# A change to a kernel

A Trainium2 kernel in raw Bass. Each change is traced through the code before it is run; then its result is given, and at the end why.

## The inputs

From the reference program:

~~~python
D_MODEL = 1024
BATCH = 1
SEQ = 512
DEPTH = 1
SB_HEADS = 8
SB_HEAD_DIM = 64
SB_WIDTH = SB_HEADS * SB_HEAD_DIM
Q_BLOCK = 128
CONV_GROUPS = 8
CONV_GROUP_DIM = 64
CONV_WIDTH = CONV_GROUPS * CONV_GROUP_DIM
CONV_KSIZE = 3
N_BRANCHES = 2
N_GROUPS = 4
EXPERTS_PER_GROUP = 8
N_EXPERTS = N_GROUPS * EXPERTS_PER_GROUP
TOP_K_IN_GROUP = 2
D_EXPERT = 256
NORM_EPS = 1e-6
IN_SIZES = (SB_WIDTH, SB_WIDTH, SB_WIDTH, CONV_WIDTH, CONV_WIDTH, CONV_WIDTH, D_MODEL, D_MODEL)
IN_PROJ_WIDTH = sum(IN_SIZES)
IN_SPLITS = tuple(int(s) for s in np.cumsum(IN_SIZES)[:-1])
GRID_W = 64
CTX_LEN = 256
EPS = 1e-6
N_HEADS = 8
N_KV_HEADS = 2
HEAD_DIM = 64
AXIS_ROPE_DIM = HEAD_DIM // 2
ROPE_THETA = 10000.0
HY_DIM = D_MODEL // 2
HY_ORDER = 2
HY_SHORT = 3
HY_EMB_BANDS = 16
HY_EMB_DIM = 1 + 2 * HY_EMB_BANDS
HY_FFN = 64
HY_FAST_DECAY = 0.3
HY_SLOW_DECAY = 1.5
HY_TARGET = 1e-2
Q_DIM = N_HEADS * HEAD_DIM
KV_DIM = N_KV_HEADS * HEAD_DIM
HY_COLS = (HY_ORDER + 1) * HY_DIM
def setup_inputs(seed=0):
    out = dict(first_inputs(seed))
    for name, value in second_inputs(seed + 1).items():
        if name != "x":
            out[name + "_2"] = value
    return out
def setup_inputs(seed=0):
    import zlib
    import numpy as np
    out = dict(_drawn_inputs(seed))
    spreads = {}
    factors = {'k_norm_g': 3.023,
     'b_router_group': 3.774,
     'b_router_expert': 2.779,
     'ctx_2': 3.385,
     'ada_b_2': 2.683,
     'norm_mix_g_2': 6.455,
     'norm_ffn_g_2': 28.336,
     'q_norm_g_2': 36.821,
     'k_norm_g_2': 38.227,
     'hy_conv_b_2': 6.514,
     'hf_b1_2': 7.449,
     'hf_b2_2': 6.213,
     'hf_b3_2': 4.853,
     'hf_freq_2': 8.0,
     'final_norm_g_2': 7.887}
    for name, (base, spread) in spreads.items():
        noise = np.random.default_rng([zlib.crc32(name.encode()), seed]).standard_normal(out[name].shape)
        drawn = base * np.exp(spread * noise) if base else spread * noise
        out[name] = __import__('jax').numpy.asarray(drawn.astype(out[name].dtype))
    for name, factor in factors.items():
        out[name] = (out[name] * factor).astype(out[name].dtype)
    return out
~~~

## The kernel

This version passes the check below. Parts that the changes do not touch are left out, as marked.

~~~python
import math
import numpy as np
import concourse.bass as bass
from concourse import mybir
S = 512
D = 1024
EPS = 1e-6
BIG = 1.0e30
PCOLS = {}
_n = 0
for _name, _w in [("g1", 8), ("gf1", 8), ("qg1", 1), ("kg1", 1), ("cw", 12), ("rb", 36), ("ab", 48),
                  ("g2", 8), ("gf2", 8), ("gfin", 8), ("qg2", 1), ("kg2", 1), ("hcw", 36), ("hcb", 12),
                  ("hb1", 1), ("hb2", 1), ("hb3", 1), ("hfr", 1), ("cc", 16)]:
    PCOLS[_name] = (_n, _n + _w)
    _n += _w
PTOTAL = _n
CNAMES = ["ident", "ones", "blk", "linc", "smask", "nmask", "iota", "rot"]
class Engine:
    def __init__(self, sem):
        self.sem, self.n, self.items, self.seen = sem, 0, [], {}
    def wait(self, *toks):
        for t in toks:
            if t is None:
                continue
            if isinstance(t, list):
                self.wait(*t)
                continue
            sem, val = t
            if self.seen.get(id(sem), 0) < val:
                self.seen[id(sem)] = val
                self.items.append((None, sem, val))
    def do(self, fn, *after, sig=True):
        self.wait(*after)
        if not sig:
            self.items.append((fn, None, 0))
            return None
        self.n += 1
        self.items.append((fn, self.sem, 1))
        return (self.sem, self.n)
    def last(self):
        return (self.sem, self.n) if self.n else None
    def run(self, eng):
        for fn, sem, val in self.items:
            if fn is None:
                eng.wait_ge(sem, val)
            else:
                ins = fn()
                if sem is not None:
                    ins.then_inc(sem, val)
class Counter:
    def __init__(self, sem):
        self.sem, self.n = sem, 0
class Place:
    def __init__(self, ap, sem=None):
        self.ap, self.free, self.counter = ap, [], Counter(sem)
class Pool:
    def __init__(self, places):
        self.q = list(places)
    def get(self):
        return self.q.pop(0)
    def put(self, place, *toks):
        place.free = list(toks)
        self.q.append(place)
def program(nc, A, out):
    f32 = mybir.dt.float32
    u32 = mybir.dt.uint32
    ALU = mybir.AluOpType
    ACT = mybir.ActivationFunctionType
    AX = mybir.AxisListType
    from contextlib import ExitStack
    ctx = ExitStack()
    with ctx:
        def sb(name, cols, dt=f32):
            return ctx.enter_context(nc.sbuf_tensor(name, [128, cols], dt))
        def sem(name):
            return ctx.enter_context(nc.semaphore(name))
        def dsem(name):
            return Counter(sem(name))
        v, a, t = nc.vector, nc.scalar, nc.tensor
        PE, DVE, SC, GP, SP = (Engine(sem(n)) for n in ("s_pe", "s_dve", "s_act", "s_pool", "s_sp"))
        def dma(queue, eng, counter, dst, src, *after):
            counter.n += 16
            sem_ = counter.sem
            queue.wait(*after)
            queue.items.append((lambda: eng.dma_start(dst, src), sem_, 16))
            return (sem_, counter.n)
        def dma_call(queue, counter, call, *after):
            counter.n += 16
            queue.wait(*after)
            queue.items.append((call, counter.sem, 16))
            return (counter.sem, counter.n)
        X = sb("X", 8 * S)[:, :].rearrange("p (k n) -> p k n", k=8)
        H = sb("H", 8 * S)[:, :].rearrange("p (k n) -> p k n", k=8)
        NSLOT = 4
        slots = Pool([Place(sb(f"W{i}", 4096)[:, :], sem(f"s_w{i}")) for i in range(NSLOT)])
        NA = 46
        arena = sb("arena", NA * S)
        TMP = sb("tmp", 5 * S)
        CST = sb("cst", len(CNAMES) * 128)
        PAR = sb("par", PTOTAL)
        MODS = sb("mods", 136)
        TID = sb("tid", 4, u32)
        banks = Pool([Place(ctx.enter_context(nc.psum_tensor(f"P{i}", [128, 512], f32))[:, :]) for i in range(8)])
        Wd = nc.dram_tensor("w_scratch", [8, 128, 128 * 64], f32).ap()
        NT = 39
        Hd = nc.dram_tensor("h_rows", [S, D], f32).ap()
        Ld = nc.dram_tensor("slot_list", [128 * NT, 1], u32).ap()
        Yd = nc.dram_tensor("y_rows", [128 * NT, D], f32).ap()
        def reg(at, n):
            assert at + n <= NA
            return arena[:, at * S:(at + n) * S]
        def tiles(at, n):
            return reg(at, n).rearrange("p (k n) -> p k n", k=n)
        def cst(name):
            i = CNAMES.index(name)
            return CST[:, i * 128:(i + 1) * 128]
        def par(name, i=None):
            lo, hi = PCOLS[name]
            return PAR[:, lo:hi] if i is None else PAR[:, lo + i:lo + i + 1]
        ident, ones, blk = cst("ident"), cst("ones"), cst("blk")
        tmp = [TMP[:, i * S:(i + 1) * S] for i in range(5)]
        def tt(out_, in0, in1, op, *after):
            return DVE.do(lambda: v.tensor_tensor(out=out_, in0=in0, in1=in1, op=op), *after)
        def ts(out_, in0, s1, s2, op0, op1, *after):
            if op1 is None:
                return DVE.do(lambda: v.tensor_scalar(out=out_, in0=in0, scalar1=s1, scalar2=None, op0=op0), *after)
            return DVE.do(lambda: v.tensor_scalar(out=out_, in0=in0, scalar1=s1, scalar2=s2, op0=op0, op1=op1), *after)
        def stt(out_, in0, s, in1, op0, op1, *after):
            return DVE.do(lambda: v.scalar_tensor_tensor(out=out_, in0=in0, scalar=s, in1=in1, op0=op0, op1=op1), *after)
        def vcopy(out_, in_, *after):
            return DVE.do(lambda: v.tensor_copy(out_, in_), *after)
        def act(out_, in_, fn, *after, bias=None, scale=None, acc=None):
            kw = {}
            if bias is not None:
                kw["bias"] = bias
            if scale is not None:
                kw["scale"] = scale
            if acc is not None:
                kw["accum_out"] = acc
            return SC.do(lambda: a.activation(out_, in_, fn, **kw), *after)
        def mms(out_, pairs, *after, start=True, stop=True):
            PE.wait(*after)
            n = len(pairs)
            tok = None
            for i, (l, r) in enumerate(pairs):
                st, sp = start and i == 0, stop and i == n - 1
                tok = PE.do(lambda l=l, r=r, st=st, sp=sp: t.matmul(out_, l, r, start=st, stop=sp), sig=i == n - 1)
            return tok
        def transpose(out_, in_, *after, sig=True):
            return PE.do(lambda: t.transpose(out_, in_, ident), *after, sig=sig)
        MUL, ADD, SUB = ALU.mult, ALU.add, ALU.subtract
        def load(pieces, *after):
            s = slots.get()
            tok = None
            for lo, hi, view, src in pieces:
                dst = s.ap[:, lo:hi]
                if view:
                    dst = view(dst)
                tok = dma(SP, nc.sync, s.counter, dst, src, s.free, *after)
            s.ready = tok
            return s
        k8 = lambda ap: ap.rearrange("p (k n) -> p k n", k=8)
        k4 = lambda ap: ap.rearrange("p (k n) -> p k n", k=4)
        k2 = lambda ap: ap.rearrange("p (k n) -> p k n", k=2)
        def load_cols(w, lo, hi):
            n = hi - lo
            return load([(0, 8 * n, k8, w[:, lo:hi].rearrange("(k p) n -> p k n", p=128))])
        def load_half(w):
            return load([(0, 4096, k4, w.rearrange("(k p) n -> p k n", p=128))])
# ... lines 170 to 173 left out
        t_x = dma(SP, nc.sync, d_x, X, A["x"].rearrange("(k p) n -> p k n", p=128))
        for e in (PE, DVE, SC, GP):
            e.wait(t_c, t_p)
        last_r = [None]
        def factor(srcs, lhs, inv, n, *after):
            b = banks.get()
            PE.wait(b.free)
            sq_free = factor_sq
            tok = None
# ... lines 183 to 199 left out
        def norm(src, gain, *after):
            r, tr = factor([src[:, k, :] for k in range(8)], ones, 1.0 / D, S, *after)
            toks = []
            for k in range(8):
                toks.append(stt(H[:, k, :], src[:, k, :], gain(k), r, MUL, MUL, tr))
            last_r[0] = toks[-1]
            return toks[-1]
        def proj(slot, c, h_tok, width=512):
            b = banks.get()
            w = slot.ap[:, 0:8 * width].rearrange("p (k n) -> p k n", k=8)
            tok = mms(b.ap, [(w[:, k, c * 128:(c + 1) * 128], H[:, k, :]) for k in range(8)], b.free, slot.ready, h_tok)
            return b, tok
        def drain(gen):
            for _ in gen:
                pass
        def mix(*gens):
            gens = list(gens)
            while gens:
                for g in list(gens):
                    try:
                        next(g)
                    except StopIteration:
                        gens.remove(g)
        t_h = norm(X, lambda k: par("g1", k), t_x)
        Q, K, V, AT = tiles(0, 4), tiles(4, 4), tiles(8, 4), tiles(12, 4)
        CB, CC, CU = tiles(16, 4), tiles(20, 4), tiles(24, 4)
        GA, GB = tiles(28, 8), tiles(36, 8)
        w_in = A["w_in"]
        def head_norm(dst, b, tok, gain):
            t0 = act(dst, b.ap, ACT.Copy, tok)
            r, tr = factor([dst], blk, 1.0 / 64, S, t0)
            banks.put(b, t0)
            t1 = stt(dst, dst, gain, r, MUL, MUL, tr)
            last_r[0] = t1
            return t1
# ... lines 235 to 253 left out
        OFF = [0, 512, 896, 1152]
        ZB = [reg(36, 10)[:, 0:1280], reg(36, 10)[:, 1280:2560]]
        EB = [reg(36, 10)[:, 2560:3840], reg(36, 10)[:, 3840:5120]]
# ... lines 257 to 259 left out
        def attention():
            for h in range(8):
                j, po = h // 2, 64 * (h % 2)
                Z, E = ZB[h % 2], EB[h % 2]
# ... lines 264 to 280 left out
                for i in range(4):
                    n = 512 - 128 * i
                    b = banks.get()
                    PE.wait(b.free, t5)
                    for jj in range(i, 4):
                        l = cst("linc") if jj == i else ones
# ... lines 287 to 297 left out
                b = banks.get()
                PE.wait(b.free, te, t_v)
                for i in range(4):
                    tok = PE.do(lambda i=i, b=b, Z=Z, h=h, po=po: t.matmul(
# ... lines 302 to 342 left out
        t_gb = [None] * 8
        def gates(dst, w, lo, toks, *after):
            for half in range(2):
                s = load_cols(w, lo + half * 512, lo + half * 512 + 512)
                for c in range(4):
                    b, tok = proj(s, c, t_h)
                    i = half * 4 + c
                    toks[i] = act(dst[:, i, :], b.ap, ACT.Sigmoid, tok, *after)
                    banks.put(b, toks[i])
                    yield
                slots.put(s, tok)
# ... lines 354 to 369 left out
        def out_proj(w, M, t_m, add):
            for half in range(2):
                s = load_cols(w, half * 512, half * 512 + 512)
                wv = k8(s.ap)
                for c in range(4):
                    b = banks.get()
                    tok = mms(b.ap, [(wv[:, k, c * 128:(c + 1) * 128], M[:, k, :]) for k in range(8)], b.free, s.ready, t_m)
                    t1 = add(half * 4 + c, b, tok)
                    banks.put(b, t1)
                slots.put(s, tok)
            return t1
        t_x = out_proj(A["w_out"], GA, t_m, lambda c, b, tok: tt(X[:, c, :], X[:, c, :], b.ap, ADD, tok))
        MOD, SCC = MODS[:, 0:96].rearrange("p (k n) -> p k n", n=2), MODS[:, 96:112].rearrange("p (k n) -> p k n", n=2)
        G2, GF2 = MODS[:, 112:128], MODS[:, 128:136]
        t_g2 = None
        def ada():
            nonlocal t_g2
            t_sc = act(SCC, par("cc").rearrange("p (k n) -> p k n", n=2), ACT.Silu)
            b = banks.get()
            PE.wait(b.free, t_sc)
            for i in range(12):
                s = load_cols(A["ada_w"], i * 512, i * 512 + 512)
# ... lines 392 to 403 left out
        t_h = norm(X, lambda k: par("gf1", k), t_x)
        base = [0]
        scr = reg(0, 8)
        def small(n):
            base[0] += n
            return scr[:, base[0] - n:base[0]]
        WR = small(8 * 36).rearrange("p (k n) -> p k n", k=8)
# ... lines 411 to 416 left out
        LG = small(4 * 36).rearrange("p (k n) -> p k n", k=4)
# ... lines 418 to 421 left out
        t1 = DVE.do(lambda: v.memset(L8, -BIG), t_lg)
# ... lines 423 to 425 left out
        UI = small(32).bitcast(u32).rearrange("p (k n) -> p k n", k=4)
        UJ = small(32).bitcast(u32).rearrange("p (k n) -> p k n", k=4)
        iota = cst("iota")
        R4 = range(4)
        def each(f, *after):
            return [f(q) for q in R4]
# ... lines 432 to 453 left out
        OHK = [small(128).rearrange("p (k n) -> p k n", k=4) for _ in range(2)]
        tko = []
        for kk, src in ((0, J8f[:, :, 0:1]), (1, J8f[:, :, 1:2])):
# ... lines 457 to 464 left out
        WK = small(8).rearrange("p (k q) -> p k q", k=2)
        twk = [tt(WK[:, kk, :], ND[:, :, 3 + kk], SM[:, :, 1], MUL, tgw, th) for kk in range(2)]
        MI = small(128).rearrange("p (k n) -> p k n", k=4)
        tmi = tt(MI, OHK[0], OHK[1], ADD, tkk)
        b = banks.get()
        PE.wait(b.free)
        for q in R4:
            mms(b.ap[:, q * 32:(q + 1) * 32], [(ones, MI[:, qq, :]) for qq in range(q)] + [(cst("smask"), MI[:, q, :])], tmi)
        tok = mms(b.ap[:, 128:160], [(ones, MI[:, qq, :]) for qq in R4])
        RK, NE = small(128).rearrange("p (k n) -> p k n", k=4), small(32)
        OVF, CUM, AA, SL, TL, PO, IX = small(32), small(32), *(small(128).rearrange("p (k n) -> p k n", k=4) for _ in range(5))
        t1 = vcopy(RK, b.ap[:, 0:128].rearrange("p (k n) -> p k n", k=4), tok)
        t2 = vcopy(NE, b.ap[:, 128:160], tok)
        banks.put(b, t1, t2)
        t3 = ts(OVF, NE, 128.5, None, ALU.is_gt, None, t2)
        t3 = stt(OVF, NE, 256.5, OVF, ALU.is_gt, ADD, t3)
        t3 = stt(OVF, NE, 384.5, OVF, ALU.is_gt, ADD, t3)
        t4 = DVE.do(lambda: v.tensor_tensor_scan(out=CUM, data0=ones[:, 0:32], data1=OVF, initial=0.0, op0=MUL, op1=ADD), t3)
        EI = small(7 * 32).rearrange("p (o n) -> p o n", o=7)
        EF, EU = small(8), small(8).bitcast(u32)
# ... lines 485 to 493 left out
        t9 = tt(CUM, CUM, OVF, SUB, t5)
        t9 = stt(CUM, CUM, 31.0, iota[:, 0:32], ADD, SUB, t9)
        t9 = tt(TL, AA, CUM.unsqueeze(1).broadcast_to([128, 4, 32]), ADD, t9)
        t9 = tt(TL, TL, IX, MUL, t9, t7)
        t9 = tt(TL, TL, iota[:, 0:32].unsqueeze(1).broadcast_to([128, 4, 32]), ADD, t9)
        t10 = stt(PO, TL, 128.0, SL, MUL, ADD, t9, t8)
        t11 = stt(IX, SL, float(NT), TL, MUL, ADD, t9)
        PF, PU = small(16), small(16).bitcast(u32)
        tmpk = AA
        tl = t11
        for n_, (kk, src) in enumerate(((0, PO), (1, PO), (0, IX), (1, IX))):
# ... lines 505 to 507 left out
        LST = small(40).bitcast(u32)[:, 0:NT]
        d_l, d_g, d_sc = dsem("d_l"), dsem("d_g"), dsem("d_sc")
        t_z = DVE.do(lambda: v.memset(LST, 0), t_pu)
        t_z = dma(GP, nc.gpsimd, d_l, Ld.rearrange("(p n) o -> p (n o)", p=128), LST, t_z)
        GP.wait(t_z, t_tid)
        for n_ in range(8):
            kk, q = n_ // 4, n_ % 4
# ... lines 515 to 519 left out
        HT = tiles(8, 8).rearrange("p (q c) n -> p q (c n)", q=4)
        d_ht = dsem("d_ht")
        for q in R4:
            tcp = []
            for c in range(2):
                b = banks.get()
                PE.wait(b.free)
                for i in range(4):
                    tok = transpose(b.ap[:, i * 128:(i + 1) * 128], H[:, 4 * c + i, q * 128:(q + 1) * 128], t_h, sig=i == 3)
# ... lines 529 to 532 left out
        GX = Pool([Place(reg(16 + 2 * i, 2), sem(f"s_gx{i}")) for i in range(3)])
        XTP = Pool([Place(reg(22 + 2 * i, 2).rearrange("p (k n) -> p k n", k=8)) for i in range(2)])
        SGP = Pool([Place(reg(26 + i, 1)) for i in range(2)])
        AVP = Pool([Place(reg(28 + i, 1)[:, 0:256].rearrange("p (k n) -> p k n", k=2)) for i in range(2)])
        YSP = Pool([Place(reg(30 + 2 * i, 2), sem(f"s_ys{i}")) for i in range(3)])
        eid = {}
        def expert(name, e):
            if e < 32:
                return lambda: A[name][e]
            return lambda: A[name][bass.ds(eid[e], 1)].rearrange("a d f -> (a d) f")
        def load_expert(i):
            if i >= 32:
                SP.wait(t_ei)
                def read():
                    eid[i] = nc.sync.value_load(EU[0:1, i - 32:i - 31], min_val=0, max_val=31)
                SP.items.append((read, None, 0))
            s = slots.get()
            for lo, name in ((0, "w_gate"), (256, "w_up")):
                src = expert(name, i)
                s.ready = dma_call(SP, s.counter, lambda s=s, lo=lo, src=src: nc.sync.dma_start(
                    k8(s.ap)[:, :, lo:lo + 256], src().rearrange("(k p) n -> p k n", p=128)), s.free)
            return s
        def load_down(i):
            s = slots.get()
            n = 2 if i < 31 else 1
            for j in range(n):
                src = expert("w_down", i + j)
                s.ready = dma_call(SP, s.counter, lambda s=s, j=j, src=src: nc.sync.dma_start(
                    s.ap[:, 2048 * j:2048 * j + 2048].rearrange("p (k n) -> p k n", k=2), src().rearrange("(k p) n -> p k n", p=128)), s.free)
            return s
        def tile_in(i):
# ... lines 564 to 569 left out
            for c in range(2):
                b = banks.get()
                PE.wait(b.free, tg)
                for k in range(4):
                    tok = transpose(b.ap[:, k * 128:(k + 1) * 128], g.ap[:, (4 * c + k) * 128:(4 * c + k + 1) * 128], sig=k == 3)
# ... lines 575 to 582 left out
        def tile_up(i, x, ready):
            s = load_expert(i)
            w = k8(s.ap)
            b = banks.get()
            tok = mms(b.ap, [(x.ap[:, k, :], w[:, k, :]) for k in range(8)], b.free, s.ready, ready)
            slots.put(s, tok)
            XTP.put(x, tok)
            g = SGP.get()
            t1 = act(g.ap[:, 0:256], b.ap[:, 0:256], ACT.Silu, tok, g.free)
            t2 = tt(g.ap[:, 256:512], g.ap[:, 0:256], b.ap[:, 256:512], MUL, t1, g.free)
            banks.put(b, t2)
            return g, t2
        def tile_mid(g, t2):
            b = banks.get()
            PE.wait(b.free, t2)
            for k in range(2):
                tok = transpose(b.ap[:, k * 128:(k + 1) * 128], g.ap[:, 256 + k * 128:384 + k * 128], sig=k == 1)
            SGP.put(g, tok)
            av = AVP.get()
            t3 = vcopy(av.ap, b.ap[:, 0:256].rearrange("p (k n) -> p k n", k=2), tok, av.free)
            banks.put(b, t3)
            return av, t3
# ... lines 605 to 637 left out
        for q in R4:
# ... lines 639 to 646 left out
            for c in range(2):
                b = banks.get()
                PE.wait(b.free, t2)
                for k in range(4):
                    tok = transpose(b.ap[:, k * 128:(k + 1) * 128], g0.ap[:, (4 * c + k) * 128:(4 * c + k + 1) * 128], sig=k == 3)
# ... lines 652 to 655 left out
        def modulated(src, dst, n, gain, shift, *after):
            r, tr = factor([src[:, k, :] for k in range(8)], ones, 1.0 / D, n, *after)
            for k in range(8):
                t1 = stt(dst[:, k, :], src[:, k, :], gain(k), r, MUL, MUL, tr)
                t2 = ts(dst[:, k, :], dst[:, k, :], shift(k), None, ADD, None, t1)
            last_r[0] = t1
            return t2
        t_h = modulated(X, H, S, lambda k: G2[:, k:k + 1], lambda k: MOD[:, k, 0:1], t_x, t_g2)
        CX = reg(1, 4).rearrange("p (k n) -> p k n", k=8)
        HC = reg(5, 4).rearrange("p (k n) -> p k n", k=8)
# ... lines 666 to 669 left out
        KK = reg(9, 2)[:, 0:768]
        VV = reg(11, 2)[:, 0:768].rearrange("p (k n) -> p k n", n=128)
        QQ = tiles(13, 4)
        COS, SIN = reg(17, 1), reg(18, 1)
# ... lines 674 to 695 left out
        tok = mms(b.ap, [(w[:, k, 0:128], H[:, k, :]) for k in range(8)], b.free, s.ready, t_h)
        t_k1 = head_norm2(KK[:, 0:512], b, tok, 512, par("kg2", 0), True)
        b = banks.get()
        tok = mms(b.ap[:, 0:256], [(w[:, k, 0:128], HC[:, k, :]) for k in range(8)], b.free, t_hc)
# ... lines 700 to 702 left out
        b2 = banks.get()
        PE.wait(b.free, b2.free)
        for c in range(4):
            tok = mms(b.ap[:, c * 128:(c + 1) * 128], [(H[:, k, c * 128:(c + 1) * 128], w[:, k, 128:256]) for k in range(8)])
# ... lines 707 to 709 left out
        t1 = act(VV[:, 0:4, :], b.ap.rearrange("p (k n) -> p k n", n=128), ACT.Copy, tok)
# ... lines 711 to 720 left out
        PR = [reg(5, 2)[:, 0:768], reg(7, 2)[:, 0:768]]
        PT = reg(19, 6).rearrange("p (k n) -> p k n", k=6)
        STT = reg(25, 1)
        t_a2 = [None] * 8
        def attention2():
# ... lines 726 to 728 left out
            for j in range(4):
                for g in range(2):
# ... lines 731 to 733 left out
                    for q in range(4):
# ... lines 735 to 738 left out
                        ba, bb = banks.get(), banks.get()
                        PE.wait(ba.free, bb.free)
                        t0 = mms(ba.ap, [(lq, KK[po:po + 64, 0:512])], t_qq[j], t_kk)
                        t1 = mms(bb.ap[:, 0:256], [(lq, KK[po:po + 64, 512:768])])
# ... lines 743 to 754 left out
                        ba, bb = banks.get(), banks.get()
                        PE.wait(ba.free, bb.free, m6)
                        for i in range(6):
                            o = (ba, bb)[i // 4].ap[:, (i % 4) * 128:(i % 4) * 128 + 128]
# ... lines 759 to 771 left out
        KF = tiles(26, 18)
        SB_, DB_ = tiles(10, 4), tiles(14, 4)
        DEC = None
        drain(attention2())
        PE_att = t_a2
        HM = reg(5, 1)
        FW = reg(19, 7)
        ZF, FW1, FW2, FW3, FW4, SKB = FW[:, 0:512], FW[:, 512:576], FW[:, 576:640], FW[:, 640:704], FW[:, 768:2816], FW[:, 2816 - 256:3584]
        SKB = reg(8, 2)
# ... lines 781 to 789 left out
        FC, FS = k4(s_f1.ap[:, 0:2048]), k4(s_f1.ap[:, 2048:4096])
        FST, DEC = k4(s_f2.ap[:, 0:2048]), k4(s_f2.ap[:, 2048:4096])
        MAGIC = 12582912.0
# ... lines 793 to 795 left out
        src, tok_s = ZF[0:33, :], t_f
# ... lines 797 to 816 left out
        for o in range(2):
# ... lines 818 to 831 left out
            b = banks.get()
            PE.wait(b.free)
            nn = 0
            for c in range(4):
# ... lines 836 to 885 left out
        UT, YC, YS = tiles(18, 4), tiles(5, 4), tiles(22, 4)
        def short(dst, c, tile, b, tok, *after):
            w = lambda j: par("hcw", j * 12 + c)
            raw = tmp[c % 2]
            t0 = act(raw, b.ap, ACT.Copy, tok, factor_sq[c % 2])
            banks.put(b, t0)
            t1 = ts(dst, raw, w(1), par("hcb", c), MUL, ADD, t0, *after)
            t2 = stt(dst[:, 1:S], raw[:, 0:S - 1], w(0), dst[:, 1:S], MUL, ADD, t1)
            t3 = stt(dst[:, 0:S - 1], raw[:, 1:S], w(2), dst[:, 0:S - 1], MUL, ADD, t2)
            factor_sq[c % 2] = t3
            return t3
        def hy_part(dst, i, *after):
            s = load_cols(w2, i * 512, i * 512 + 512)
            toks = []
            for c in range(4):
                b, tok = proj(s, c, t_h)
                toks.append(short(dst[:, c, :], i * 4 + c, c, b, tok, *after))
            slots.put(s, tok)
            return toks
        def to_tokens(dst, src, ready, *after):
            toks = []
            for q in range(4):
                b = banks.get()
                PE.wait(b.free, ready)
                for c in range(4):
                    tok = transpose(b.ap[:, c * 128:(c + 1) * 128], src[:, c, q * 128:(q + 1) * 128], sig=c == 3)
                toks.append(act(dst[:, q, :], b.ap, ACT.Copy, tok, *after))
                banks.put(b, toks[-1])
            return toks, tok
# ... lines 915 to 951 left out
        HY = X1
# ... lines 953 to 967 left out
        t_x = out_proj(A["w_out_2"], GA2, t_m,
                       lambda c, b, tok: stt(X[:, c, :], b.ap, MOD[:, 16 + c, 0:1], X[:, c, :], MUL, ADD, tok))
        t_h = modulated(X, H, S, lambda k: GF2[:, k:k + 1], lambda k: MOD[:, 24 + k, 0:1], t_x)
        QP = tiles(1, 16)
# ... lines 972 to 976 left out
                t_qp[i * 4 + c] = act(QP[:, i * 4 + c, :], b.ap, ACT.Copy, tok, t_x)
                banks.put(b, t_qp[i * 4 + c])
            slots.put(s, tok)
        s_key = load([(0, 2048, None, A["keys"])])
        KEY = s_key.ap[:, 0:2048].rearrange("p (i n) -> p i n", i=16)
        SC1, SC2 = reg(17, 4).rearrange("p (i n) -> p i n", i=16), reg(21, 4).rearrange("p (i n) -> p i n", i=16)
        CD1, CD2 = reg(25, 4).rearrange("p (h k j) -> p h k j", h=8, k=16), reg(29, 4).rearrange("p (h k j) -> p h k j", h=8, k=16)
        EQ = reg(33, 4).rearrange("p (h k j) -> p h k j", h=8, k=16)
        SMALL = reg(37, 6)
        VAL = SMALL[:, 0:256].rearrange("p (i k) -> p i k", i=16)
        IDX = SMALL[:, 256:512].bitcast(u32).rearrange("p (i k) -> p i k", i=16)
        IDF = SMALL[:, 512:768].rearrange("p (i k) -> p i k", i=16)
        BST = SMALL[:, 768:896].rearrange("p (h k) -> p h k", h=8)
        POS = SMALL[:, 896:1024].bitcast(u32).rearrange("p (h k) -> p h k", h=8)
        PHI = SMALL[:, 1024:1152].bitcast(u32).rearrange("p (h k) -> p h k", h=8)
        PLO = SMALL[:, 1152:1280].bitcast(u32).rearrange("p (h k) -> p h k", h=8)
        PHF = SMALL[:, 1280:1408].rearrange("p (h k) -> p h k", h=8)
        PLF = SMALL[:, 1408:1536].rearrange("p (h k) -> p h k", h=8)
        I1 = SMALL[:, 1536:1664].rearrange("p (h k) -> p h k", h=8)
        I2 = SMALL[:, 1664:1792].rearrange("p (h k) -> p h k", h=8)
        GW = SMALL[:, 1792:1920].rearrange("p (h k) -> p h k", h=8)
        GS = SMALL[:, 1920:1928]
        GR = SMALL[:, 1928:1936]
        I1T, I2T, GT = reg(43, 1), reg(44, 1), reg(45, 1)
        IT = [(I1, I1T), (I2, I2T), (GW, GT)]
        iota16 = iota[:, 0:16].unsqueeze(1).broadcast_to([128, 128, 16])
        t_it = []
        t_s_free = t_tr_free = None
        for q in range(4):
            t_sc = []
            for g in range(4):
                b = banks.get()
                PE.wait(b.free, s_key.ready)
                for i in range(4):
                    ii = g * 4 + i
                    tok = mms(b.ap[:, i * 128:(i + 1) * 128], [(QP[:, ii, q * 128:(q + 1) * 128], KEY[:, ii, :])], t_qp[ii])
                t_sc.append(act(SC1[:, g * 4:g * 4 + 4, :], b.ap.rearrange("p (i n) -> p i n", i=4), ACT.Copy, tok, t_s_free))
                banks.put(b, t_sc[-1])
            def top16(n, src, alt, val, idx, ready, *after):
                ta = [DVE.do(lambda i=i: v.max(val(i)[:, 0:8], src(i)), ready, *after) for i in range(n)]
                tb = [DVE.do(lambda i=i: v.max_index(idx(i)[:, 0:8], val(i)[:, 0:8], src(i)), ta[i]) for i in range(n)]
                tr = [DVE.do(lambda i=i: v.match_replace(alt(i), val(i)[:, 0:8], src(i), -3.0e38), ta[i]) for i in range(n)]
                ta = [DVE.do(lambda i=i: v.max(val(i)[:, 8:16], alt(i)), tr[i]) for i in range(n)]
                tb2 = [DVE.do(lambda i=i: v.max_index(idx(i)[:, 8:16], val(i)[:, 8:16], alt(i)), ta[i]) for i in range(n)]
                return tb2[-1]
            DVE.wait(DVE.last())
            t1 = top16(16, lambda i: SC1[:, i, :], lambda i: SC2[:, i, :], lambda i: VAL[:, i, :], lambda i: IDX[:, i, :], t_sc)
            t_s_free = t1
# ... lines 1025 to 1050 left out
            u5 = tt(GW, GW, GR.unsqueeze(2).broadcast_to([128, 8, 16]), MUL, u4)
            b = banks.get()
            PE.wait(b.free, t9, u5)
            for i, (src, dst) in enumerate(IT):
                tok = transpose(b.ap[:, i * 128:(i + 1) * 128], src.rearrange("p h k -> p (h k)"), sig=i == 2)
            t_tr_free = tok
            for i, (src, dst) in enumerate(IT):
                t_it.append(act(dst[:, q * 128:(q + 1) * 128], b.ap[:, i * 128:(i + 1) * 128], ACT.Copy, tok, t_x))
            banks.put(b, t_it[-1])
        slots.put(s_key, tok)
        WS = [reg(1, 16), reg(17, 16)]
        OH = reg(33, 8).rearrange("p (r s n) -> p r s n", r=16, s=2)
        oh_free = [None] * 4
        ws_free = [None, None]
        d_ws = [dsem("d_ws0"), dsem("d_ws1")]
        t_w = []
        for tb_ in range(8):
            wv = WS[tb_ % 2].rearrange("p (i t) -> p i t", t=64)
            for g in range(16):
                r0 = (g % 4) * 4
                toks = []
                for i in range(4):
                    n = tb_ * 64 + g * 4 + i
                    o2, o1 = OH[:, r0 + i, 0, :], OH[:, r0 + i, 1, :]
                    ts(o2, iota, I2T[:, n:n + 1], None, ALU.is_equal, None, t_it, oh_free[g % 4], t_tr_free)
                    toks.append(ts(o1, iota, I1T[:, n:n + 1], GT[:, n:n + 1], ALU.is_equal, MUL))
                b = banks.get()
                PE.wait(b.free, toks)
                for i in range(4):
                    tok = mms(b.ap[:, i * 128:(i + 1) * 128], [(OH[:, r0 + i, 0, :], OH[:, r0 + i, 1, :])])
                oh_free[g % 4] = tok
                t1 = act(wv[:, :, g * 4:g * 4 + 4].rearrange("p i t -> p t i"), b.ap.rearrange("p (t i) -> p t i", t=4), ACT.Copy,
                         tok, ws_free[tb_ % 2])
                banks.put(b, t1)
            ws_free[tb_ % 2] = dma(SC, nc.scalar, d_ws[tb_ % 2], Wd[tb_], WS[tb_ % 2], t1)
            t_w = [ws_free[0], ws_free[1]]
        Y = tiles(1, 8)
        GE = [tiles(9, 4), tiles(13, 4)]
        wring = Pool([Place(reg(17 + 4 * i, 4), sem(f"s_wr{i}")) for i in range(3)])
        for p_ in wring.q:
            p_.free = [t_w, tok]
        ge_free = [None, None]
        t_yy = [None] * 8
        def peer_up(c):
            s = load([(0, 4096, k8, A["u"][c])])
            wr = wring.get()
            wt = dma(SP, nc.sync, wr.counter, wr.ap.rearrange("p (b i) -> p b i", b=8),
                     Wd.rearrange("b p (c i) -> c p b i", c=32)[c], wr.free, t_w)
            ww = wr.ap.rearrange("p (b i t) -> p i b t", b=8, i=4)
            w = k8(s.ap)
            ge = GE[c % 2]
            toks = []
            for i in range(4):
                b = banks.get()
                tok = mms(b.ap, [(w[:, k, i * 128:(i + 1) * 128], H[:, k, :]) for k in range(8)], b.free, s.ready, t_h)
                t1 = act(ge[:, i, :], b.ap, ACT.Gelu_apprx_tanh, tok, ge_free[c % 2], t_w)
                banks.put(b, t1)
                g3 = ge[:, i, :].rearrange("p (b t) -> p b t", b=8)
                toks.append(tt(g3, g3, ww[:, i, :, :], MUL, t1, wt))
            slots.put(s, tok)
            wring.put(wr, toks[-1])
            return toks
        def peer_down(c, ready):
            s = load([(0, 4096, k4, A["v"][c * 512:(c + 1) * 512, :].rearrange("(k p) n -> p k n", p=128))])
            w = k4(s.ap)
            for d in range(8):
                b = banks.get()
                tok = mms(b.ap, [(w[:, k, d * 128:(d + 1) * 128], GE[c % 2][:, k, :]) for k in range(4)], b.free, s.ready, ready)
                if c == 0:
                    t_yy[d] = vcopy(Y[:, d, :], b.ap, tok, t_w)
                else:
                    t_yy[d] = tt(Y[:, d, :], Y[:, d, :], b.ap, ADD, tok, t_yy[d])
                banks.put(b, t_yy[d])
            ge_free[c % 2] = tok
            slots.put(s, tok)
        ready = peer_up(0)
        for c in range(32):
            nxt = peer_up(c + 1) if c < 31 else None
            peer_down(c, ready)
            ready = nxt
        for d in range(8):
            t_x = stt(X[:, d, :], Y[:, d, :], MOD[:, 40 + d, 0:1], X[:, d, :], MUL, ADD, t_yy[d])
        PE.wait(t_x)
        t_h = norm(X, lambda k: par("gfin", k), t_x, PE.last())
        t_o = dma(SP, nc.sync, d_o, out.rearrange("(k p) n -> p k n", p=128), H, t_h)
        SP.wait(t_o)
        block = ctx.enter_context(nc.Block())
        @block.sync
        def _(eng):
            SP.run(eng)
        @block.gpsimd
        def _(eng):
            GP.run(eng)
        @block.scalar
        def _(eng):
            SC.run(eng)
        @block.vector
        def _(eng):
            DVE.run(eng)
        @block.tensor
        def _(eng):
            PE.run(eng)
# ... lines 1153 to 1190 left out
def layout(I):
    c = np.ascontiguousarray
    def cols(x):
        return np.asarray(x).reshape(-1, 128).T
    def twice(x):
        return np.concatenate([x, x]).reshape(128, 1)
    def pad(x):
        return np.concatenate([x, x]).reshape(128, 1)
# ... lines 1199 to 1212 left out
    w_in_2 = np.concatenate([w2[:, 768:2304], qc, w2[:, 2304:4352], w2[:, 512:768]], axis=1)
    wa = I["w_attn_out_2"][0].reshape(2, 4, 64, D).transpose(1, 0, 2, 3).reshape(512, D)
    keys = np.stack([I["peer_keys1_2"][0], I["peer_keys2_2"][0]], axis=1)
    u = I["peer_u_2"][0].reshape(32, 512, 8, 128).transpose(0, 3, 2, 1)
    skip = np.broadcast_to(I["hy_skip_2"][0].reshape(1, 1024), (128, 1024))
    out = {
        "params": c(params), "x": c(I["x"][0].T), "ctx": c(I["ctx_2"][0].T),
# ... lines 1220 to 1229 left out
def kernel(**inputs):
# ... lines 1231 to 1235 left out
    feeds, A = {}, {}
    for name, x in arrays.items():
        feeds[f"in_{name}"] = x
        A[name] = nc.dram_tensor(f"in_{name}", x.shape, mybir.dt.from_np(x.dtype), kind="ExternalInput").ap()
    if "u" in A:
        A["u"] = A["u"]
    out = nc.dram_tensor("out_0", (D, S), mybir.dt.float32, kind="ExternalOutput").ap()
    program(nc, A, out)
    r = run_bass_kernel_spmd(nc, [feeds], core_ids=[0])
    return np.ascontiguousarray(r.results[0]["out_0"].T)[None]
~~~

## The check

Each version is built for the chip and then run in the instruction-level simulator with its race detector on. The run must end, and the outputs must be finite and agree with the reference within bounds. A version can fail by a data race, a semaphore race, a deadlock, NaN or inf, wrong values, a read of memory that it has not written, or a refusal by the build. The simulator fills memory that was never written with NaN and refuses most reads of bytes that still belong to an earlier tile.

## Change 1, to the kernel above

~~~diff
--- before.py
+++ after.py
@@ -64,14 +64,17 @@
 def program(nc, A, out):
     f32 = mybir.dt.float32
     u32 = mybir.dt.uint32
+    bf16 = mybir.dt.bfloat16
+    f32r = mybir.dt.float32r
     ALU = mybir.AluOpType
     ACT = mybir.ActivationFunctionType
     AX = mybir.AxisListType
     from contextlib import ExitStack
     ctx = ExitStack()
     with ctx:
-        def sb(name, cols, dt=f32):
-            return ctx.enter_context(nc.sbuf_tensor(name, [128, cols], dt))
+        def sb(name, cols, dt=f32, stack=None, side=None):
+            return (stack or ctx).enter_context(nc.sbuf_tensor(name, [128, cols], dt, side=side))
+        early, ring = ExitStack(), ExitStack()
         def sem(name):
             return ctx.enter_context(nc.semaphore(name))
         def dsem(name):
@@ -92,16 +95,16 @@
         X = sb("X", 8 * S)[:, :].rearrange("p (k n) -> p k n", k=8)
         H = sb("H", 8 * S)[:, :].rearrange("p (k n) -> p k n", k=8)
         NSLOT = 4
-        slots = Pool([Place(sb(f"W{i}", 4096)[:, :], sem(f"s_w{i}")) for i in range(NSLOT)])
+        slots = Pool([Place(sb(f"W{i}", 4096, f32, ring, "right")[:, :], sem(f"s_w{i}")) for i in range(NSLOT)])
         NA = 46
-        arena = sb("arena", NA * S)
         TMP = sb("tmp", 5 * S)
         CST = sb("cst", len(CNAMES) * 128)
         PAR = sb("par", PTOTAL)
         MODS = sb("mods", 136)
         TID = sb("tid", 4, u32)
+        arena = sb("arena", NA * S, f32, early)
         banks = Pool([Place(ctx.enter_context(nc.psum_tensor(f"P{i}", [128, 512], f32))[:, :]) for i in range(8)])
-        Wd = nc.dram_tensor("w_scratch", [8, 128, 128 * 64], f32).ap()
+        Wd = nc.dram_tensor("w_scratch", [16, 128, 128 * 32], f32).ap()
         NT = 39
         Hd = nc.dram_tensor("h_rows", [S, D], f32).ap()
         Ld = nc.dram_tensor("slot_list", [128 * NT, 1], u32).ap()
@@ -149,6 +152,11 @@
         def transpose(out_, in_, *after, sig=True):
             return PE.do(lambda: t.transpose(out_, in_, ident), *after, sig=sig)
         MUL, ADD, SUB = ALU.mult, ALU.add, ALU.subtract
+        def split(hi, lo, x, *after):
+            t1 = act(hi, x, ACT.Copy, *after)
+            return tt(lo, x, hi.bitcast(f32), SUB, t1)
+        def three(wh, wl, xh, xl):
+            return [(wh, xh), (wh, xl), (wl, xh)]
         def load(pieces, *after):
             s = slots.get()
             tok = None
@@ -977,8 +985,15 @@
                 t_qp[i * 4 + c] = act(QP[:, i * 4 + c, :], b.ap, ACT.Copy, tok, t_x)
                 banks.put(b, t_qp[i * 4 + c])
             slots.put(s, tok)
-        s_key = load([(0, 2048, None, A["keys"])])
-        KEY = s_key.ap[:, 0:2048].rearrange("p (i n) -> p i n", i=16)
+        KEY = TMP[:, 0:2048].rearrange("p (i n) -> p i n", i=16)
+        t_key = dma(SP, nc.sync, dsem("d_key"), KEY, A["keys"].rearrange("p (i n) -> p i n", i=16), t_h, DVE.last(), PE.last())
+        t_ring = PE.last()
+        ring.close()
+        HR = [sb(f"hr{i}", 8 * S, f32r, None, "right")[:, :].rearrange("p (k n) -> p k n", k=8) for i in range(2)]
+        raw = Pool([Place(sb(f"raw{i}", 2048, f32, None, "right")[:, :], sem(f"s_rw{i}")) for i in range(3)])
+        for p_ in raw.q:
+            p_.free = [t_ring]
+        t_hr = [split(HR[0][:, k, :], HR[1][:, k, :], H[:, k, :], t_ring, t_h) for k in range(8)]
         SC1, SC2 = reg(17, 4).rearrange("p (i n) -> p i n", i=16), reg(21, 4).rearrange("p (i n) -> p i n", i=16)
         CD1, CD2 = reg(25, 4).rearrange("p (h k j) -> p h k j", h=8, k=16), reg(29, 4).rearrange("p (h k j) -> p h k j", h=8, k=16)
         EQ = reg(33, 4).rearrange("p (h k j) -> p h k j", h=8, k=16)
@@ -997,8 +1012,9 @@
         GW = SMALL[:, 1792:1920].rearrange("p (h k) -> p h k", h=8)
         GS = SMALL[:, 1920:1928]
         GR = SMALL[:, 1928:1936]
-        I1T, I2T, GT = reg(43, 1), reg(44, 1), reg(45, 1)
-        IT = [(I1, I1T), (I2, I2T), (GW, GT)]
+        I1T, I2T = (reg(43, 1).bitcast(bf16)[:, i * 512:(i + 1) * 512] for i in range(2))
+        GT = [reg(44, 2).bitcast(bf16)[:, i * 512:(i + 1) * 512] for i in range(3)]
+        IT = [I1, I2, GW]
         iota16 = iota[:, 0:16].unsqueeze(1).broadcast_to([128, 128, 16])
         t_it = []
         t_s_free = t_tr_free = None
@@ -1006,7 +1022,7 @@
             t_sc = []
             for g in range(4):
                 b = banks.get()
-                PE.wait(b.free, s_key.ready)
+                PE.wait(b.free, t_key)
                 for i in range(4):
                     ii = g * 4 + i
                     tok = mms(b.ap[:, i * 128:(i + 1) * 128], [(QP[:, ii, q * 128:(q + 1) * 128], KEY[:, ii, :])], t_qp[ii])
@@ -1051,78 +1067,111 @@
             u5 = tt(GW, GW, GR.unsqueeze(2).broadcast_to([128, 8, 16]), MUL, u4)
             b = banks.get()
             PE.wait(b.free, t9, u5)
-            for i, (src, dst) in enumerate(IT):
+            for i, src in enumerate(IT):
                 tok = transpose(b.ap[:, i * 128:(i + 1) * 128], src.rearrange("p h k -> p (h k)"), sig=i == 2)
             t_tr_free = tok
-            for i, (src, dst) in enumerate(IT):
-                t_it.append(act(dst[:, q * 128:(q + 1) * 128], b.ap[:, i * 128:(i + 1) * 128], ACT.Copy, tok, t_x))
-            banks.put(b, t_it[-1])
-        slots.put(s_key, tok)
-        WS = [reg(1, 16), reg(17, 16)]
-        OH = reg(33, 8).rearrange("p (r s n) -> p r s n", r=16, s=2)
-        oh_free = [None] * 4
+            qs = slice(q * 128, (q + 1) * 128)
+            t_it.append(act(I1T[:, qs], b.ap[:, 0:128], ACT.Copy, tok, t_x))
+            t_it.append(act(I2T[:, qs], b.ap[:, 128:256], ACT.Copy, tok))
+            rest = EQ[:, 0:1, 0:8, :].rearrange("p h k j -> p (h k j)")
+            w1 = vcopy(GT[0][:, qs], b.ap[:, 256:384], tok, t9)
+            w2_ = tt(rest, b.ap[:, 256:384], GT[0][:, qs], SUB, w1)
+            w3 = vcopy(GT[1][:, qs], rest, w2_)
+            w4 = tt(rest, rest, GT[1][:, qs], SUB, w3)
+            t_it.append(vcopy(GT[2][:, qs], rest, w4))
+            banks.put(b, t_it[-1], t_it[-2], w2_)
+        WS = [reg(1, 8), reg(9, 8)]
+        OB = [[reg(17 + 10 * r, 10).bitcast(bf16)[:, 2048 * i:2048 * i + 2048].rearrange("p (i t) -> p i t", t=16) for i in range(5)]
+              for r in range(2)]
+        IOX = reg(37, 2).bitcast(bf16)[:, 0:2048].rearrange("p (i t) -> p i t", t=16)
+        t_iox = vcopy(IOX, iota.unsqueeze(2).broadcast_to([128, 128, 16]), t_it, DVE.last())
+        ob_free = [None, None]
         ws_free = [None, None]
         d_ws = [dsem("d_ws0"), dsem("d_ws1")]
-        t_w = []
-        for tb_ in range(8):
-            wv = WS[tb_ % 2].rearrange("p (i t) -> p i t", t=64)
-            for g in range(16):
-                r0 = (g % 4) * 4
-                toks = []
+        for g in range(32):
+            tb_, wv = g // 2, WS[(g // 2) % 2].rearrange("p (i t) -> p i t", t=32)
+            o2, o1, oa, ob, oc = OB[g % 2]
+            ns = slice(g * 16, g * 16 + 16)
+            rows = lambda ap: ap[:, ns].unsqueeze(1).broadcast_to([128, 128, 16])
+            c1 = tt(o2, IOX, rows(I2T), ALU.is_equal, t_iox, t_it, ob_free[g % 2])
+            c2 = tt(o1, IOX, rows(I1T), ALU.is_equal)
+            c3 = [tt(x, o1, rows(GT[i]), MUL, c2) for i, x in enumerate((oa, ob, oc))]
+            for f in range(4):
+                b = banks.get()
+                PE.wait(b.free, c1, c3)
                 for i in range(4):
-                    n = tb_ * 64 + g * 4 + i
-                    o2, o1 = OH[:, r0 + i, 0, :], OH[:, r0 + i, 1, :]
-                    ts(o2, iota, I2T[:, n:n + 1], None, ALU.is_equal, None, t_it, oh_free[g % 4], t_tr_free)
-                    toks.append(ts(o1, iota, I1T[:, n:n + 1], GT[:, n:n + 1], ALU.is_equal, MUL))
-                b = banks.get()
-                PE.wait(b.free, toks)
-                for i in range(4):
-                    tok = mms(b.ap[:, i * 128:(i + 1) * 128], [(OH[:, r0 + i, 0, :], OH[:, r0 + i, 1, :])])
-                oh_free[g % 4] = tok
-                t1 = act(wv[:, :, g * 4:g * 4 + 4].rearrange("p i t -> p t i"), b.ap.rearrange("p (t i) -> p t i", t=4), ACT.Copy,
+                    n = f * 4 + i
+                    tok = mms(b.ap[:, i * 128:(i + 1) * 128], [(o2[:, :, n], x[:, :, n]) for x in (oa, ob, oc)])
+                h0 = (g % 2) * 16 + f * 4
+                t1 = act(wv[:, :, h0:h0 + 4].rearrange("p i t -> p t i"), b.ap.rearrange("p (t i) -> p t i", t=4), ACT.Copy,
                          tok, ws_free[tb_ % 2])
                 banks.put(b, t1)
-            ws_free[tb_ % 2] = dma(SC, nc.scalar, d_ws[tb_ % 2], Wd[tb_], WS[tb_ % 2], t1)
-            t_w = [ws_free[0], ws_free[1]]
-        Y = tiles(1, 8)
-        GE = [tiles(9, 4), tiles(13, 4)]
-        wring = Pool([Place(reg(17 + 4 * i, 4), sem(f"s_wr{i}")) for i in range(3)])
-        for p_ in wring.q:
-            p_.free = [t_w, tok]
+            ob_free[g % 2] = tok
+            if g % 2:
+                ws_free[tb_ % 2] = dma(SC, nc.scalar, d_ws[tb_ % 2], Wd[tb_], WS[tb_ % 2], t1)
+        t_w = [ws_free[0], ws_free[1], tok, t1, c3[-1]]
+        early.close()
+        GE = [[sb(f"ge{i}{p}", 4 * S, f32r)[:, :].rearrange("p (k n) -> p k n", k=4) for p in range(2)] for i in range(2)]
+        parts = Pool([Place([sb(f"part{i}{p}", 2048, f32r)[:, :] for p in range(2)]) for i in range(2)])
+        Y = sb("y", 8 * S)[:, :].rearrange("p (k n) -> p k n", k=8)
+        wring = Pool([Place(sb(f"wr{i}", 4 * S)[:, :], sem(f"s_wr{i}")) for i in range(2)])
+        GTMP = [sb(f"gt{i}", S)[:, :] for i in range(2)]
+        for p_ in wring.q + parts.q:
+            p_.free = [t_w]
         ge_free = [None, None]
+        gt_free = [None, None]
         t_yy = [None] * 8
+        def load_split(src, k):
+            r = raw.get()
+            tok = dma(SP, nc.sync, r.counter, r.ap.rearrange("p (k n) -> p k n", k=k), src, r.free)
+            s = parts.get()
+            s.ready = split(s.ap[0], s.ap[1], r.ap, tok, s.free)
+            raw.put(r, s.ready)
+            return s, [x.rearrange("p (k n) -> p k n", k=k) for x in s.ap]
         def peer_up(c):
-            s = load([(0, 4096, k8, A["u"][c])])
             wr = wring.get()
-            wt = dma(SP, nc.sync, wr.counter, wr.ap.rearrange("p (b i) -> p b i", b=8),
+            wt = dma(SP, nc.sync, wr.counter, wr.ap.rearrange("p (b i) -> p b i", b=16),
                      Wd.rearrange("b p (c i) -> c p b i", c=32)[c], wr.free, t_w)
-            ww = wr.ap.rearrange("p (b i t) -> p i b t", b=8, i=4)
-            w = k8(s.ap)
-            ge = GE[c % 2]
+            ww = wr.ap.rearrange("p (b i t) -> p i b t", b=16, i=4)
+            gh, gl = GE[c % 2]
             toks = []
-            for i in range(4):
-                b = banks.get()
-                tok = mms(b.ap, [(w[:, k, i * 128:(i + 1) * 128], H[:, k, :]) for k in range(8)], b.free, s.ready, t_h)
-                t1 = act(ge[:, i, :], b.ap, ACT.Gelu_apprx_tanh, tok, ge_free[c % 2], t_w)
-                banks.put(b, t1)
-                g3 = ge[:, i, :].rearrange("p (b t) -> p b t", b=8)
-                toks.append(tt(g3, g3, ww[:, i, :, :], MUL, t1, wt))
-            slots.put(s, tok)
-            wring.put(wr, toks[-1])
+            for half in range(2):
+                s, (wh, wl) = load_split(A["u"][2 * c + half], 8)
+                for j in range(2):
+                    i = 2 * half + j
+                    b = banks.get()
+                    js = slice(j * 128, (j + 1) * 128)
+                    tok = mms(b.ap, [p for k in range(8) for p in three(wh[:, k, js], wl[:, k, js], HR[0][:, k, :], HR[1][:, k, :])],
+                              b.free, s.ready, t_hr)
+                    g = GTMP[i % 2]
+                    t1 = act(g, b.ap, ACT.Gelu_apprx_tanh, tok, gt_free[i % 2], t_w)
+                    banks.put(b, t1)
+                    g3 = g.rearrange("p (b t) -> p b t", b=16)
+                    t2 = tt(g3, g3, ww[:, i, :, :], MUL, t1, wt)
+                    t3 = split(gh[:, i, :], gl[:, i, :], g, t2, ge_free[c % 2])
+                    gt_free[i % 2] = t3
+                    toks.append(t3)
+                parts.put(s, tok)
+            wring.put(wr, t2)
             return toks
         def peer_down(c, ready):
-            s = load([(0, 4096, k4, A["v"][c * 512:(c + 1) * 512, :].rearrange("(k p) n -> p k n", p=128))])
-            w = k4(s.ap)
-            for d in range(8):
-                b = banks.get()
-                tok = mms(b.ap, [(w[:, k, d * 128:(d + 1) * 128], GE[c % 2][:, k, :]) for k in range(4)], b.free, s.ready, ready)
-                if c == 0:
-                    t_yy[d] = vcopy(Y[:, d, :], b.ap, tok, t_w)
-                else:
-                    t_yy[d] = tt(Y[:, d, :], Y[:, d, :], b.ap, ADD, tok, t_yy[d])
-                banks.put(b, t_yy[d])
+            gh, gl = GE[c % 2]
+            vs = A["v"][c * 512:(c + 1) * 512, :].rearrange("(k p) n -> p k n", p=128)
+            for half in range(2):
+                s, (wh, wl) = load_split(vs[:, :, half * 512:half * 512 + 512], 4)
+                for j in range(4):
+                    d = half * 4 + j
+                    b = banks.get()
+                    js = slice(j * 128, (j + 1) * 128)
+                    tok = mms(b.ap, [p for k in range(4) for p in three(wh[:, k, js], wl[:, k, js], gh[:, k, :], gl[:, k, :])],
+                              b.free, s.ready, ready)
+                    if c == 0:
+                        t_yy[d] = vcopy(Y[:, d, :], b.ap, tok, t_w)
+                    else:
+                        t_yy[d] = tt(Y[:, d, :], Y[:, d, :], b.ap, ADD, tok, t_yy[d])
+                    banks.put(b, t_yy[d])
+                parts.put(s, tok)
             ge_free[c % 2] = tok
-            slots.put(s, tok)
         ready = peer_up(0)
         for c in range(32):
             nxt = peer_up(c + 1) if c < 31 else None
@@ -1213,7 +1262,7 @@
     w_in_2 = np.concatenate([w2[:, 768:2304], qc, w2[:, 2304:4352], w2[:, 512:768]], axis=1)
     wa = I["w_attn_out_2"][0].reshape(2, 4, 64, D).transpose(1, 0, 2, 3).reshape(512, D)
     keys = np.stack([I["peer_keys1_2"][0], I["peer_keys2_2"][0]], axis=1)
-    u = I["peer_u_2"][0].reshape(32, 512, 8, 128).transpose(0, 3, 2, 1)
+    u = I["peer_u_2"][0].reshape(64, 256, 8, 128).transpose(0, 3, 2, 1)
     skip = np.broadcast_to(I["hy_skip_2"][0].reshape(1, 1024), (128, 1024))
     out = {
         "params": c(params), "x": c(I["x"][0].T), "ctx": c(I["ctx_2"][0].T),
@@ -1237,8 +1286,6 @@
     for name, x in arrays.items():
         feeds[f"in_{name}"] = x
         A[name] = nc.dram_tensor(f"in_{name}", x.shape, mybir.dt.from_np(x.dtype), kind="ExternalInput").ap()
-    if "u" in A:
-        A["u"] = A["u"]
     out = nc.dram_tensor("out_0", (D, S), mybir.dt.float32, kind="ExternalOutput").ap()
     program(nc, A, out)
     r = run_bass_kernel_spmd(nc, [feeds], core_ids=[0])
~~~

### Trace

1. The diff in order.
 - `sb` gains `stack` and `side`. The W ring moves to the right side under `ring`, and the arena is allocated last under `early`.
 - `Wd` becomes [16,128,4096].
 - `split` and `three` are new.
 - KEY moves to `TMP[:, 0:2048]` with `d_key`. The ring closes, then HR (2 x 4096 f32r) and raw (3 x 2048) are allocated.
 - I1T, I2T and GT become bf16 in regions 43-45. IT becomes a plain list.
 - The evacuation of the transposed bank is divided between ACT and DVE, with `rest` in EQ.
 - One-hots are built 16 tokens at a time in OB, from IOX. WS shrinks to 8 regions each.
 - The arena closes. GE, parts, Y, wring and GTMP are newly allocated.
 - `peer_up` and `peer_down` use halves and f32r triples.
 - `u` becomes 64 blocks of 256. A no-op line goes.

2. Space, in bytes per partition.
 - Left side before the arena: X and H 32768, TMP 10240, CST 4096, PAR 208 x 4 = 832, MODS 544, TID 16, together 48496.
 - With the arena (94208) and the ring (65536) the total is 208240.
 - After both closes: GE 32768, parts 32768, Y 16384, wring 16384, GTMP 4096, together 102400. Right side: HR 32768 plus raw 24576 = 57344. The total is again 208240.
 - The Trainium skill's SBUF page gives about 208 KiB usable, 212992. It fits.

3. Does HR or raw overwrite a W slot in use? `t_ring = PE.last()` is taken after the q projection. Its four 512-column loads take the four slots in turn, each waiting on that slot's `free`, and PE waits each `s.ready`. The splits carry `t_ring, t_h`, and `p_.free = [t_ring]` holds the raw DMAs. Lines 972-976 are left out, but the printed tail shows the puts.

4. Does KEY in TMP meet an older user? The DMA waits `t_h, DVE.last(), PE.last()`, and `t_h` ends the `modulated` chain that reads `r`. PE waits `t_key` before the scores. At the end `norm(X, ..., t_x, PE.last())` comes after every KEY read. The body of `factor` is partly left out; the printed call passes those tokens.

5. bf16 regions. Region 43 holds 1024 bf16, I1T and I2T at 512 each; 44-45 hold 2048, of which GT uses 1536. OB[0] spans 17-26 and OB[1] 27-36, each 10240 bf16 = 5 x 2048. IOX is 37-38. PE reads I1, I2 and GW from SMALL columns 1536-1919, region 40, outside IOX. `t_iox` waits `t_it, DVE.last()`, so the DVE users of SC, CD and EQ have finished.

6. One transposed bank, q = 0. PE fills columns 0-383 of `b`, and `tok` signals. Then
 `t_it.append(act(I1T[:, qs], b.ap[:, 0:128], ACT.Copy, tok, t_x))`, and I2T from 128:256 on ACT;
 `w1 = vcopy(GT[0][:, qs], b.ap[:, 256:384], tok, t9)` on DVE, then `w2_ = tt(rest, b.ap[:, 256:384], GT[0][:, qs], SUB, w1)`.
 Does anything order the ACT reads against the DVE reads? ACT waits `tok` and the old `t_x`. DVE waits `tok` and `t9`; `t9` was already waited by PE before the transposes. Neither waits on the other. Both are released by the same `tok`, on all 128 partitions of the same 2 KiB bank.
 The removed loop read all three parts on ACT alone, so this pairing is new.
 The Trainium skill's PSUM page states that any two different engines among TensorE, ScalarE and VectorE on one bank and quadrant at once raise PSUM_COLLISION, ScalarE read with VectorE read included, and disjoint columns included. The pair recurs for q = 1, 2 and 3. `banks.put(b, t_it[-1], t_it[-2], w2_)` protects only the next owner of the bank.

7. Values of the three-part gate. w2_ waits w1, w3 waits w2_, w4 waits w3, and the last copy waits w4. `rest` is 1 x 8 x 16 = 128 columns of EQ. The next q begins with `DVE.wait(DVE.last())`, so EQ is not overwritten early. Only one DVE input is in PSUM, and the narrow outputs go to SBUF. Sound.

8. One-hots, g = 0, 15, 31. tb_ = 0, 7, 15; h0 runs 0-12 for even g and 16-28 for odd g. c1 carries `ob_free`; c2 and c3 follow on the same queue, and c3 waits c2. PE waits c1 and c3. Each of the four column groups finishes its three matmuls before the next `start=True`, so clearing the bank's bits loses no open sum. The WS write follows PE's `tok`, after PE's QP reads, and waits `ws_free[tb_ % 2]`, so each `d_ws` has one DMA in flight.

9. Layout of Wd. A write is `(i t)` with t = 32. A read chunk is 128 columns = 4 i x 32 t, and b = 16 gives 2048 columns, matching `ww` and `g3`. A token is b*32 + t. `u[2c+half]` is [128,8,256], and i = 2*half + j gives expert (2c+half)*256 + j*128. The v halves are [128,4,512]. All indices agree.

10. Reuse of the arena's bytes. `t_w` gathers both WS DMAs, the last PE `tok`, ACT `t1` and DVE `c3[-1]`. Parts and wring carry it in `free`; GTMP's activation and Y's copy wait on it directly. GE is written after the GTMP chain.

11. Peer loop.
 - raw is released by the DVE subtract, which follows the ACT copy of the same raw.
 - parts are released by PE's `tok`; the lo write inherits that wait through t1.
 - GTMP is released by t3.
 - `peer_up(c+1)` writes GE[(c+1)%2] after `ge_free` from `peer_down(c-1)`.
 - Every wait names an earlier-issued operation, so no cycle appears for c = 0, 16 or 31.
 - The f32r operands are written by ACT and DVE under that dtype; hi and lo cover the rounding.

12. Weighing. Space, indices, ring and arena reuse and the peer loop close on their tokens. Step 6 remains: ACT and DVE start together on one PSUM bank with no wait between them, in each of four trips. Both accesses are reads, which leaves some doubt whether the detector reports them, but the hardware rule counts them as a collision. The forecast is a PSUM bank conflict at the gate evacuation.

Verdict before the run: it fails with a data race (chance of passing: 42 in 100).

### Result

The version failed with a data race.

~~~text
PsumBankConflict: PSUM bank conflict (core 0): Activation READ(P6) and the earlier DVE READ(P6) both use PSUM bank 6, partitions 0-31, and nothing orders them: the earlier instruction is DVE instruction #1339 and engine Activation is only synchronized with DVE instructions through #1338.
Prior Instruction I-6004 : DVE TensorCopy wait:S[s_pe]>=788 out=[dt.bfloat16@arena_set+45056:[[47104, 128], [1, 128]]] in=[dt.float32@P6_set+256:[[512, 128], [1, 128]]]  update:S[s_dve]++1
Current Instruction I-2132 : ACT Activation wait:S[s_pe]>=788 out=[dt.bfloat16@arena_set+44032:[[47104, 128], [1, 128]]] in=[dt.float32@P6_set:[[512, 128], [1, 128]], 0, 1, 0] func=ActivationFunctionType.Copy  update:S[s_act]++1
~~~

## Trying a fix

Step 6 found it: I-6004 is `w1` and I-2132 the `I1T` copy, both released by `S[s_pe]>=788` on P6. The repair tried here orders the two engines' reads; `t_it[-1]`, at that line the `I2T` copy's token, puts every DVE read after both ACT reads.

~~~diff
--- before.py
+++ after.py
@@ -1075,5 +1075,5 @@
             t_it.append(act(I2T[:, qs], b.ap[:, 128:256], ACT.Copy, tok))
             rest = EQ[:, 0:1, 0:8, :].rearrange("p h k j -> p (h k j)")
-            w1 = vcopy(GT[0][:, qs], b.ap[:, 256:384], tok, t9)
+            w1 = vcopy(GT[0][:, qs], b.ap[:, 256:384], tok, t9, t_it[-1])
             w2_ = tt(rest, b.ap[:, 256:384], GT[0][:, qs], SUB, w1)
             w3 = vcopy(GT[1][:, qs], rest, w2_)
~~~

ACT runs both copies in order, so the `I2T` token covers both, and `w2_` follows `w1`. The ACT copies wait only on earlier work, so no cycle appears, and no byte is added. The other printed banks of the change have one reading engine each. What remains is a second fault hidden behind this stop: the one-hot build, the arena's reuse, or the f32r products' accuracy. The traced tokens and indices there make a pass likely. Chance of passing: 80 in 100.

The patched version passed the check.

The run confirms that the added wait removes the conflict and that no second fault lay behind it in this check; the patched version was not run on a chip. It is a cure: a real semaphore wait puts `w1` and `w2_` after both ScalarE copies. It gives up the overlap of the two engines' reads. Transposing `GW` into a bank of its own would also separate them, but no run tested that.

## Why change 1 failed

The rule that decides the case is in the Trainium skill's PSUM page: ScalarE and VectorE may not access one bank and quadrant at once, even when both read and their columns are disjoint. Before the change, all three parts were copied by ScalarE alone, whose queue kept them apart. A chip would be harmed where the reads overlap: the page measured a collision error and wrong data for that pairing.

The trace in hindsight. The forecast of the trace was right, and step 6 decided it: it put the two engines' waits side by side, found only the shared `tok`, and applied the rule.

Step 12's doubt whether the detector reports two reads is settled: it does. That the pair recurs for q = 1, 2 and 3 follows from the code, while the message names one pair.

Steps 3 and 4 lean partly on left-out lines, the q projection and `factor`. The patched version differs from the failing one only in the added wait, so its pass bears out steps 8 to 11 in the simulator.

To carry over. When the evacuation of one bank and quadrant of PSUM is split between ScalarE and VectorE, look for a chain of waits, direct or through another engine, that orders one engine's read after the other's. A shared wait on the producing matmul does not separate them, even for reads of disjoint columns.
